# A change to a kernel

A Trainium2 kernel in raw Bass. Each change is traced through the code before it is run; then its result is given, and at the end why.

## The inputs

From the reference program:

~~~python
D_MODEL = 1024
BATCH = 1
SEQ = 512
DEPTH = 2
GRID_W = 64
Q_BLOCK = 128
ROPE_THETA = 10000.0
EPS = 1e-6
GQA_HEADS = 8
GQA_KV_HEADS = 2
GQA_GROUP = GQA_HEADS // GQA_KV_HEADS
GQA_HEAD_DIM = 64
GQA_WIDTH = GQA_HEADS * GQA_HEAD_DIM
GQA_KV_WIDTH = GQA_KV_HEADS * GQA_HEAD_DIM
MLA_HEADS = 8
MLA_Q_RANK = 256
MLA_KV_RANK = 128
MLA_NOPE_DIM = 64
MLA_ROPE_DIM = 32
MLA_V_DIM = 64
MLA_QK_DIM = MLA_NOPE_DIM + MLA_ROPE_DIM
MLA_WIDTH = MLA_HEADS * MLA_V_DIM
MIX_WIDTH = GQA_WIDTH + MLA_WIDTH
IN_SIZES = (GQA_WIDTH, GQA_KV_WIDTH, GQA_KV_WIDTH, MLA_Q_RANK, MLA_KV_RANK + MLA_ROPE_DIM)
IN_WIDTH = sum(IN_SIZES)
IN_OFFSETS = tuple(int(v) for v in np.cumsum(IN_SIZES)[:-1])
MEM_TOKENS = 256
MEM_HEADS = 4
MEM_HEAD_DIM = 128
MEM_WIDTH = MEM_HEADS * MEM_HEAD_DIM
N_EXPERTS = 16
EXPERT_FF = 512
EC_CAPACITY_FACTOR = 2
CHUNK = 64
D_MIX = D_MODEL
A_WIDTH = D_MIX // 4
A_HEADS = 4
A_HEAD_DIM = A_WIDTH // A_HEADS
A_BLOCK = 128
POOL_WINDOWS = (2, 4, 8, 16)
def setup_inputs(seed=0):
    out = dict(first_inputs(seed))
    for name, value in second_inputs(seed + 1).items():
        if name != "x":
            out[name + "_2"] = value
    return out
def setup_inputs(seed=0):
    import zlib
    import numpy as np
    out = dict(_drawn_inputs(seed))
    spreads = {}
    factors = {'ln_mem': 7.04, 'ln_mem_kv': 4.555, 'a_vnorm_g_2': 4.468, 'conv_b_2': 2.714}
    for name, (base, spread) in spreads.items():
        noise = np.random.default_rng([zlib.crc32(name.encode()), seed]).standard_normal(out[name].shape)
        drawn = base * np.exp(spread * noise) if base else spread * noise
        out[name] = __import__('jax').numpy.asarray(drawn.astype(out[name].dtype))
    for name, factor in factors.items():
        out[name] = (out[name] * factor).astype(out[name].dtype)
    return out
~~~

## The kernel

This version passes the check below. Parts that the changes do not touch are left out, as marked.

~~~python
from contextlib import ExitStack
import concourse.bass as bass
from concourse import mybir
F32 = mybir.dt.float32
F32R = mybir.dt.float32r
ALU = mybir.AluOpType
ACT = mybir.ActivationFunctionType
AX = mybir.AxisListType
EPS = 1e-6
KB = 1024
NT = 4
D = 1024
# ... lines 13 to 20 stand in the diff
V2 = dict(norm1=(0, 8), a_vnorm=(8, 2), b_scale=(10, 2), c_norm=(12, 4), norm2=(16, 8),
          conv_w=(24, 132), conv_b=(156, 44))
NV2 = 200
# ... lines 24 to 28 left out
OX, OH, OA, OST, OWH, OWL, OT, OC = (k * KB for k in (0, 16, 48, 136, 160, 172, 184, 196))
# ... lines 30 to 32 left out
    def mark(self, *keys):
        self.n += self.step
        for k in keys:
            self.val[k] = self.n
        return self.sem, self.step
    def point(self, *key):
        self.val[key] = self.n
    def at(self, *key):
        assert not self.strict or key in self.val, key
        return self.sem, self.val.get(key, 0)
# ... lines 43 to 47 left out
    def wait_ge(self, sem, value):
        if self.seen.get(id(sem), 0) < value:
            self.eng.wait_ge(sem, value)
            self.seen[id(sem)] = value
class Dry:
# ... lines 53 to 56 left out
    memset = dma_start = indirect_dma_start = wait_ge = then_inc = same
# ... lines 58 to 60 left out
class Order:
# ... lines 62 to 71 left out
    def do(self, *step):
        self.steps.append(step)
    def take(self):
        b = min((b for b in self.banks if not b["held"]), key=lambda b: b["since"])
        b["held"] = True
        b["n"] += 1
        return b["i"], b["n"] - 1
    def drop(self, u):
        b = self.banks[u[0]]
        assert b["held"] and b["n"] - 1 == u[1]
        self.turn += 1
        b["held"], b["since"] = False, self.turn
# ... lines 84 to 90 left out
    def load(self, after=None):
# ... lines 92 to 130 left out
    def tm(self, src, K, ntile, out, before={}):
# ... lines 132 to 149 left out
    def om(self, src, K, h, out, before={}):
# ... lines 151 to 369 left out
    def memory(self, l):
# ... lines 371 to 382 left out
        def vout(m, u, i):
            self.do("mem_v", l, m, u, i)
# ... lines 385 to 391 stand in the diff
            self.do("mem_q", l, j, u, i)
            self.drop(u)
# ... lines 394 to 437 left out
        def last():
            turn_p(6)
            values(2)
# ... lines 441 to 453 stand in the diff
        self.eload, self.ecur = NS, 0
        def used(i):
            if self.eload < n:
                self.do("eload", l, self.eload, ("chunk", i))
                self.eload += 1
            elif 3 <= i % NS < 3 + NSTAGE:
                self.limit = NCH
                self.load(("echunk", l, i))
        i, u = self.fm(("moe", l), None)
        assert self.split == self.cur == self.limit
        self.do("point", "router", l)
# ... lines 465 to 471 stand in the diff
        u = self.take()
        self.do("lg_turn", l, u)
# ... lines 474 to 486 left out
        xtok(1)
        u = self.take()
# ... lines 489 to 496 stand in the diff
        self.drop(u2)
# ... lines 498 to 527 stand in the diff
                    self.do("expert1", l, j, kc, o, u, a)
                    used(a)
                    used(a + 1)
            self.do("act", l, j, G, U)
            self.drop(G)
            self.drop(U)
        def tact(j):
# ... lines 535 to 553 stand in the diff
                self.do("scatter", l, j, f, u)
                self.do("add", ("e", l, j), f, u, ("scatter", l, j, f))
                self.drop(u)
                if j == 7:
                    self.prep(3 * l + 3, f)
        choose(0)
        turn_x(0)
        for j in range(8):
# ... lines 562 to 579 stand in the diff
    def mixer2(self, l):
        s = ("mix2", l)
# ... lines 582 to 785 left out
def f(ap):
    return ap.bitcast(F32)
class Layout:
    def __init__(self, nc, ps, dram):
        self.ps, self.dram = ps, dram
        n = [0]
        def at(name, off, shape, dt=F32):
            n[0] += 1
            return nc.alloc_sbuf_tensor_at(f"{name}_{n[0]}", shape, dt, offset=B0 + off)
        def A(name, off, shape, dt=F32):
            return at(name, OA + off, shape, dt)
        def T(name, off, shape, dt=F32):
            return at(name, OT + off, shape, dt)
# ... lines 799 to 809 left out
        self.st = at("st", oc, [128, 256])
# ... lines 811 to 820 left out
        self.nsq = [T("nsq0", 0, [128, 512]), T("nsq1", 2 * KB, [128, 512])]
        self.nrow = T("nrow", 8 * KB, [128, 512])
        self.nacc = T("nacc", 10 * KB, [128, 512])
        Rx, Rm = A("Rx", 52 * KB, [128, 512]), T("Rm", 4 * KB, [128, 512])
# ... lines 825 to 827 left out
        self.xt = at("xt", OH, [128, NT, D])
        c0 = self.c0
        self.ident = c0[:, C_ID:C_ID + 128]
# ... lines 831 to 833 left out
        self.iota = c0[:, C_IOTA:C_IOTA + 64]
        self.mhalf = c0[:, C_MH:C_MH + 16]
        self.stage = [at(f"stage{i}", OST + 4 * KB * i, [128, 1024]) for i in range(NSTAGE)]
        self.whi = [at(f"whi{i}", OWH + 4 * KB * i, [128, 1024], F32R) for i in range(NW)]
# ... lines 838 to 854 left out
        self.tmp = [T(f"tmp{i}", 2 * KB * i, [128, 512]) for i in range(6)]
        self.y1h = A("y1h", 8 * KB, [128, 4, 512], F32R)
        self.y1l = A("y1l", 0, [128, 4, 512], F32R)
        self.mq = at("mq", OH, [128, 8, 512])
        self.mk = at("mk", OH + 16 * KB, [128, 8, 512])
        Pr = [A(f"Pr{i}", (32, 42)[i] * KB, [128, 512]) for i in range(2)] + self.tmp[2:4]
        PT = [A(f"PT{i}", (60, 68, 34, 52)[i] * KB, [128, 4, 512]) for i in range(4)]
        self.mx = A("mx", 32 * KB, [128, 2, D])
        self.mj = A("mj", 40 * KB, [128, 2, D])
# ... lines 864 to 868 left out
        self.kT = A("kT", 24 * KB, [128, 4, 256])
        self.mV = A("V", 28 * KB, [128, 2, 512])
# ... lines 871 to 895 stand in the diff
        self.mask = T("mask", 5 * KB, [128, 4, 16])
        self.aff = T("aff", 10 * KB, [128, 4, 16])
        self.posT = T("posT", 10 * KB + 256, [128, 4, 16])
        self.lg = T("lg", 10 * KB + 512, [128, 4, 16])
        self.affr = T("affr", 10 * KB + 768, [128, 4, 8, 8], F32R)
        self.m8 = T("m8", 11 * KB + 768, [16, 8])
        self.lgT = T("lgT", 6 * KB, [16, 512])
# ... lines 903 to 919 left out
        self.xb = [T(f"xb{i}", 2112 * i, [128, 528]) for i in range(2)]
        self.t2 = [T(f"t2{i}", 4224 + 2 * KB * i, [128, 512]) for i in range(3)]
# ... lines 922 to 926 left out
        self.t3 = [T(f"t3{i}", 2 * KB * i, [128, 512]) for i in range(6)]
        self.fg = T("fg", 0, [128, D])
# ... lines 929 to 948 left out
    def expert(self, l, i):
        wg, wu, wd = self.dram["wg"], self.dram["wu"], self.dram["wd"]
# ... lines 951 to 957 left out
        if r < 16:
            kc, s, e = r // 4, r // 2 % 2, r % 2
# ... lines 960 to 980 left out
def vec1(M, l, n, k=0):
    c = l * NV1 + V1[n][0] + k
    return M.vecs[:, c:c + 1]
def vec2(M, l, n, k=0):
# ... lines 985 to 991 left out
def pe_program(eng, S, M, steps):
# ... lines 993 to 1008 left out
    for name, *a in steps:
# ... lines 1010 to 1269 left out
        elif name == "lg_turn":
# ... lines 1271 to 1273 left out
            for m in range(NT):
                t = pe.transpose(o[:, m * 16:(m + 1) * 16], M.lgT[:, m * 128:(m + 1) * 128], M.ident[0:16, 0:16])
            t.then_inc(*S.pe.mark(("lg_turn", l)))
        elif name == "softmax1":
# ... lines 1278 to 1280 left out
            for m in range(NT):
                t = pe.transpose(o[0:16, m * 128:(m + 1) * 128], M.aff[:, m, :], M.ident)
            t.then_inc(*S.pe.mark(("aff_turn", l)))
        elif name == "topk":
# ... lines 1285 to 1287 left out
            for m in range(NT):
                t = pe.transpose(o[:, m * 16:(m + 1) * 16], M.work[:, m * 128:(m + 1) * 128], M.ident[0:16, 0:16])
            t.then_inc(*S.pe.mark(("work_turn", l)))
        elif name == "count":
# ... lines 1292 to 1301 left out
            t.then_inc(*S.pe.mark(("count", l)))
# ... lines 1303 to 1311 left out
        elif name == "xt":
            m, half, u = a
            o = claim(u)
            for i in range(4):
                q.wait_ge(*S.dve.at("x", 9, 4 * half + i))
                t = pe.transpose(o[:, i * 128:(i + 1) * 128], M.x[:, 4 * half + i, m * 128:(m + 1) * 128], M.ident)
            t.then_inc(*S.pe.mark(("xt", m, half)))
        elif name == "gate":
            l, j, u = a
            o = claim(u)
# ... lines 1322 to 1337 stand in the diff
            if kc == 0:
                claim(u)
            w = []
            for e in range(2):
                q.wait_ge(*S.slot[(c + e) % NS].at("e", l, c + e))
                w.append(M.slots[l][(c + e) % NS])
            q.wait_ge(*S.act.at("xin", l, j, kc // 2))
            for kk in range(2):
# ... lines 1346 to 1352 stand in the diff
            l, j, u = a
            o = claim(u)
            q.wait_ge(*S.dve.at("hact", l, j))
            for i in range(4):
                t = pe.transpose(o[:, i * 128:(i + 1) * 128], M.hact[:, i * 128:(i + 1) * 128], M.ident)
            t.then_inc(*S.pe.mark(("tact", l, j)))
        elif name == "expert2":
            l, j, k, hs, Y, c = a
            w = []
            for e in range(2):
                q.wait_ge(*S.slot[(c + e) % NS].at("e", l, c + e))
                w.append(M.slots[l][(c + e) % NS])
            q.wait_ge(*S.act.at("eT", l, j))
            for h in hs:
                if k == 0:
                    claim(Y[h])
                for e in range(2):
                    r = slice(64 * e, 64 * e + 64)
                    t = pe.matmul(M.ps[Y[h][0]][r, :], M.eT[:, k, r], w[e][:, h * 512:(h + 1) * 512],
                                  start=k == 0, stop=k == 3)
            t.then_inc(*S.pe.mark(("e", l, c), ("e", l, c + 1), ("down", l, j), *(("down", l, j, h) for h in hs)))
        elif name == "scatter":
            l, j, i, u = a
            o = claim(u)[:, :]
            q.wait_ge(*S.dve.at("selT", l, j))
# ... lines 1378 to 1385 stand in the diff
            o = claim(u)
            q.wait_ge(*S.act.at("g_sq", l))
# ... lines 1388 to 1391 left out
        elif name == "g_rows":
            l, m, u = a
            o = claim(u)
            for j in range(2):
                q.wait_ge(*S.act.at("gelu_v", l, j))
                t = pe.transpose(o[:, j * 128:(j + 1) * 128], M.v[:, j, m * 128:(m + 1) * 128], M.ident)
# ... lines 1398 to 1422 left out
        elif name == "intra":
            l, h, j, u = a
            p, r = h // 2, slice(64 * (h % 2), 64 * (h % 2) + 64)
# ... lines 1426 to 1456 left out
def act_program(eng, S, M, steps):
    q, ac = Queue(eng), eng
    def copy(o, i, *keys, f=ACT.Copy, **kw):
        return ac.activation(o, i, f, **kw).then_inc(*S.act.mark(*keys))
    for name, *a in steps:
        if name == "point":
            S.act.point("point", *a)
        elif name == "start":
            ac.dma_start(M.c0[:, :], M.dram["c0"]).then_inc(*S.c0.mark(("c0",)))
            ac.dma_start(M.vecs[:, :], M.dram["vecs"]).then_inc(*S.vec.mark(("vec",)))
# ... lines 1467 to 1481 left out
        elif name == "whi":
            i, = a
            q.wait_ge(*S.stage[i % NSTAGE].at("load", i))
# ... lines 1485 to 1491 stand in the diff
            N = ntile * 128
            q.wait_ge(*S.pe.at("point", "attended", l))
# ... lines 1494 to 1529 left out
        elif name == "heads":
# ... lines 1531 to 1533 left out
            for g in range(2):
                r, o = slice(64 * g, 64 * g + 64), slice(64 - 64 * g, 128 - 64 * g)
# ... lines 1536 to 1656 left out
            q.wait_ge(*S.dve.at("lg", l))
            copy(M.lg[:, :, :], M.lg[:, :, :], ("exp", l), f=ACT.Exp)
# ... lines 1659 to 1664 stand in the diff
            copy(o, x, ("xtok", l, m, half), ("free",) + u)
# ... lines 1666 to 1674 stand in the diff
            q.wait_ge(*S.pe.at("gu", l, j, 0))
            if j:
                q.wait_ge(*S.dve.at("hact", l, j - 1))
            q.wait_ge(*S.dve.at("gate", l, j))
            copy(M.th[:, :], M.ps[G[0]][:, :], ("th", l, j), f=ACT.Tanh, scale=M.st[:, 168 + j:169 + j])
        elif name == "tact":
            l, j, u = a
            q.wait_ge(*S.pe.at("tact", l, j))
            if j:
                q.wait_ge(*S.pe.at("down", l, j - 1))
            copy(M.eT[:, :, :], M.ps[u[0]][:, :].rearrange("p (a s) -> p a s", a=4), ("eT", l, j), ("free",) + u)
        elif name == "yout":
# ... lines 1687 to 1695 stand in the diff
            q.wait_ge(*S.dve.at("rs", i))
            all_before(q, S, "mixer2", l)
# ... lines 1698 to 1781 left out
def pool_program(eng, S, M, steps):
    q, gp = Queue(eng), eng
# ... lines 1784 to 1786 left out
    def power(o, n, *keys):
        after_own()
        gp.tensor_tensor(o, o, M.mhalf[:, 0:n], ALU.pow).then_inc(*S.pool.mark(*keys))
    def row_scale(ns, m):
# ... lines 1791 to 1794 left out
        gp.tensor_scalar(o, M.st[:, m:m + 1], EPS, M.st[:, 4 + m:5 + m], ALU.add, ALU.add).then_inc(*S.pool.mark())
# ... lines 1796 to 1798 left out
    for name, *a in steps:
# ... lines 1800 to 1803 left out
        elif name == "prep":
# ... lines 1805 to 1811 left out
            gp.tensor_tensor(M.nacc[:, :], (M.nsq[0] if k == 1 else M.nacc)[:, :], M.nsq[k % 2][:, :], ALU.add).then_inc(
# ... lines 1813 to 1830 left out
        elif name == "head_rot":
# ... lines 1832 to 1837 left out
            gp.tensor_tensor(r, r, M.cosg[:, :], ALU.mult).then_inc(*S.pool.mark(("head_cos", l, tile)))
        elif name == "mk":
            l, p, u, i = a
            for h in (2 * p, 2 * p + 1):
# ... lines 1842 to 1845 left out
                gp.tensor_copy(M.mk[64:128, h, :], M.krope[64:128, :]).then_inc(*S.pool.mark(("mk", l, h)))
        elif name == "y":
            l, g, j, u = a
            if g == 0:
                q.wait_ge(*S.act.at("hi", ("y", l), j))
                after_own()
                gp.tensor_tensor(M.ygl[:, j, :], M.tmp[j % 2][:, :], f(M.ygh[:, j, :]), ALU.subtract).then_inc(
                    *S.pool.mark(("lo", ("y", l), j)))
        elif name == "mem_rows":
            l, = a
            for m in range(2):
# ... lines 1857 to 1859 left out
                gp.tensor_scalar(c, c, EPS, None, ALU.add).then_inc(*S.pool.mark())
                power(c, 1, ("mem_scale", l, m))
        elif name == "softmax0":
# ... lines 1863 to 1865 left out
            gp.memset(M.ones[:, :], 1.0).then_inc(*S.pool.mark(("ones", l)))
        elif name == "fetch":
            l, j = a
# ... lines 1869 to 1879 stand in the diff
            for t in M.xb + M.ps2:
                after_own()
                gp.memset(t[:, 0:16], 0.0).then_inc(*S.pool.mark(("edges", l)))
# ... lines 1883 to 1885 left out
            gp.memset(M.sg[64:128, :, 0:64], 0.0).then_inc(*S.pool.mark(("sg_zero", l)))
# ... lines 1887 to 1894 left out
def sp_program(eng, S, M, steps):
    q, sp = Queue(eng), eng
    for name, *a in steps:
        if name == "start":
            for m in range(NT):
                sp.dma_start(M.xn[:, m, :], M.dram["x"][m * 128:(m + 1) * 128, :]).then_inc(*S.x_in[m].mark(("x_in",)))
        elif name == "load":
            i, after = a
# ... lines 1903 to 1905 left out
            if after:
                q.wait_ge(*S.pe.at("e", *after[1:]))
            sp.dma_start(M.stage[i % NSTAGE][:, :], M.dram["wpk"][i]).then_inc(*S.stage[i % NSTAGE].mark(("load", i)))
        elif name == "start2":
            for i, t in enumerate((M.cosg, M.sing, M.mcs)):
                sp.dma_start(t[:, :], M.dram["rope1"][i]).then_inc(*S.rope.mark(("rope", 0)))
            sp.dma_start(M.lng[:, :], M.dram["fing"][0, 0:1, :].rearrange("a (k p) -> p (a k)", p=128),
                         allow_slow_non_contiguous=True).then_inc(
                *S.fing.mark(("fing", 0)))
        elif name == "mem_load":
            l, = a
            all_before(q, S, "attended", l)
            for m in range(2):
                sp.dma_start(M.mx[:, m, :], M.dram["mem"][m * 128:(m + 1) * 128, :]).then_inc(
                    *S.mem_in[m].mark(("mem", l)))
        elif name == "early":
            l, = a
            all_before(q, S, "memory", l)
            for i in (0, 1, 2, 9, 10, 11, 12):
# ... lines 1925 to 1932 stand in the diff
            elif after[0] == "chunk":
                q.wait_ge(*S.pe.at("e", l, after[1]))
            elif after[0] == "router":
                q.wait_ge(*S.pe.at("point", "router", l))
            elif after[0] == "turned":
# ... lines 1938 to 1940 left out
            sp.dma_start(M.slots[l][i % NS][:, :], M.expert(l, i)).then_inc(*S.slot[i % NS].mark(("e", l, i)))
        elif name == "xstore":
            l, m = a
            for h in range(2):
                q.wait_ge(*S.act.at("xtok", l, m, h))
# ... lines 1946 to 1952 stand in the diff
            l, = a
            all_before(q, S, "mixer2", l)
            s = M.dram["sgu"]
# ... lines 1956 to 1961 left out
            sp.dma_start(M.icnt[:, :, :], M.dram["pool"][:, 0:1024].rearrange("p (h t) -> p h t", h=2)).then_inc(
                *S.pool_in[0].mark(("pool", l)))
            sp.dma_start(M.B64[:, :], M.dram["pool"][:, 1024:1152]).then_inc(*S.pool_in[1].mark(("pool", l)))
            sp.dma_start(M.dt[:, :, :], M.dram["dtab"]).then_inc(*S.dtab.mark(("dtab", l)))
        elif name == "fg_load":
            q.wait_ge(*S.act.at("hi", ("inner", 1), 21))
            q.wait_ge(*S.dve.at("lo", ("inner", 1), 21))
            sp.dma_start(M.fg[:, :], M.dram["fing"][1]).then_inc(*S.fing.mark(("fing", 1)))
        elif name == "final":
            m, = a
            q.wait_ge(*S.dve.at("final", m))
            sp.dma_start(M.dram["out"][m * 128:(m + 1) * 128, :], M.xn[:, m, :]).then_inc(*S.out[m].mark(("out",)))
# ... lines 1974 to 1976 left out
def dve_program(eng, S, M, steps):
    q, ve = Queue(eng), eng
    def tt(o, a, b, op, *keys):
        ve.tensor_tensor(o, a, b, op).then_inc(*S.dve.mark(*keys))
    def stt(o, a, s, b, op0, op1, *keys):
        ve.scalar_tensor_tensor(out=o, in0=a, scalar=s, in1=b, op0=op0, op1=op1).then_inc(*S.dve.mark(*keys))
    def ts(o, a, s1, op0, *keys, s2=None, op1=None):
        if op1 is None:
            ve.tensor_scalar(o, a, s1, None, op0).then_inc(*S.dve.mark(*keys))
        else:
            ve.tensor_scalar(o, a, s1, s2, op0, op1).then_inc(*S.dve.mark(*keys))
    def after_own():
        q.wait_ge(S.dve.sem, S.dve.n)
    def share(kind, l, n):
# ... lines 1991 to 1993 left out
        ts(P, P, M.st[:, c + 3:c + 4], ALU.mult, ("share", kind, l, n))
# ... lines 1995 to 1998 left out
    def mshare(l, d):
# ... lines 2000 to 2003 left out
        for i in range(2):
            P = M.Pr["mem"][d % 2][:, i, :]
            ts(P, P, M.st[:, c + 6 + i:c + 7 + i], ALU.mult, ("mshare", l, d))
    q.wait_ge(*S.c0.at("c0"))
    q.wait_ge(*S.vec.at("vec"))
    for name, *a in steps:
# ... lines 2010 to 2015 left out
        elif name == "low":
# ... lines 2017 to 2021 left out
            stt(lo, M.x[:, k, :], gain(M, *src, k), f(hi), ALU.mult, ALU.subtract, ("lo", src, k))
# ... lines 2023 to 2028 left out
        elif name == "nstat":
            ns, u = a
            q.wait_ge(*S.pe.at("nstat", ns))
            ts(M.st[:, 0:4], M.ps[u[0]][:, 0:4], 1.0 / 1024, ALU.mult, ("nstat", ns), ("free",) + u, s2=EPS, op1=ALU.add)
        elif name == "nstat6":
# ... lines 2034 to 2036 left out
            ts(M.st[:, 0:4], two[:, :, 0], 1.0 / 1024, ALU.mult, ("nstat6", 0), s2=EPS, op1=ALU.add)
# ... lines 2038 to 2042 left out
            ts(M.st[:, 4:8], M.st[:, 4:8], 1.0 / 1024, ALU.mult, ("nstat6", 1), s2=EPS, op1=ALU.add)
            q.wait_ge(*S.pool.at("npow6", 1))
            tt(M.st[:, 8:12], M.st[:, 0:4], M.st[:, 4:8], ALU.mult, ("rows6",))
        elif name == "nrows":
# ... lines 2047 to 2051 left out
            for part, c in ((0, 8), (1, 0)) if ns == 6 else ((0, 0),):
                r = M.nacc if part else M.nrow
                ve.tensor_copy(r[:, :].rearrange("p (a f) -> p a f", a=NT),
                               M.st[:, c:c + NT].unsqueeze(2).to_broadcast([128, NT, 128])).then_inc(
# ... lines 2056 to 2062 left out
        elif name == "wlo":
            i, = a
            q.wait_ge(*S.whi.at("w", i))
            q.wait_ge(*S.stage[i % NSTAGE].at("load", i))
# ... lines 2067 to 2073 stand in the diff
            (s, l), us, ntile, k0 = a
            N = ntile * 128
            for k, u in enumerate(us, k0):
                hi, lo = M.acts[s, l][k]
                q.wait_ge(*S.act.at("hi", (s, l), k))
                stt(lo[:, 0:N], M.ps[u[0]][:, 0:N], gain(M, s, l, k), f(hi[:, 0:N]), ALU.mult, ALU.subtract,
# ... lines 2080 to 2097 left out
        elif name == "lnf":
# ... lines 2099 to 2103 left out
            stt(o, o, M.lng[:, k:k + 1], M.R0[:, :], ALU.mult, ALU.mult, ("lnf", k))
        elif name == "stat":
# ... lines 2106 to 2108 left out
            ts(M.st[:, col:col + NT * n], M.ps[u[0]][:, 0:NT * n], mul, ALU.mult, ("stat", l, tile), ("free",) + u, s2=EPS,
               op1=ALU.add)
        elif name == "oscale":
# ... lines 2112 to 2114 left out
            ts(M.st[:, 16 + 4 * g:20 + 4 * g], M.ps[u[0]][:, 0:4], 1.0 / 512, ALU.mult, ("oscale", l, g), ("free",) + u,
               s2=EPS, op1=ALU.add)
        elif name == "rows":
# ... lines 2118 to 2123 left out
            ve.tensor_copy(r[:, :].rearrange("p (a f) -> p a f", a=NT * n),
                           M.st[:, col:col + NT * n].unsqueeze(2).to_broadcast([128, NT * n, 128 // n])).then_inc(
# ... lines 2126 to 2251 left out
        elif name == "mem_rows":
            l, = a
            for m in range(2):
                q.wait_ge(*S.pool.at("mem_scale", l, m))
                ts(M.mj[:, m, :], M.mx[:, m, :], M.st[:, 12 + m:13 + m], ALU.mult, ("mj", l, m))
            if l == 0:
                ve.tensor_tensor_scan(M.identr[:, :], M.one.to_broadcast([128, 128]), M.ident, 0.0, ALU.mult, ALU.add).then_inc(
# ... lines 2259 to 2262 left out
                stt(M.token[:, :], M.iota[:, 0:4], 128.0, M.st[:, 255:256].to_broadcast([128, 4]), ALU.mult, ALU.subtract)
                ve.tensor_copy(M.identr[:, :], M.ident).then_inc(*S.dve.mark(("token",)))
        elif name == "softmax0":
# ... lines 2266 to 2271 left out
            tt(M.lg[:, :, :], v, M.st[:, 16:20].unsqueeze(2).to_broadcast([128, 4, 16]), ALU.subtract, ("free",) + u)
            after_own()
            q.wait_ge(*S.pool.at("npow", 3 * l + 2))
            tt(M.lg[:, :, :], M.lg[:, :, :], M.st[:, 0:4].unsqueeze(2).to_broadcast([128, 4, 16]), ALU.mult, ("lg", l))
            ve.tensor_tensor_scan(M.upto[:, :], M.one.to_broadcast([128, 128]), M.ident, 0.0, ALU.mult, ALU.add).then_inc(
                *S.dve.mark(("upto", l)))
        elif name == "softmax1":
# ... lines 2279 to 2284 left out
            tt(M.aff[:, :, :], M.lg[:, :, :], M.st[:, 24:28].unsqueeze(2).to_broadcast([128, 4, 16]), ALU.mult, ("aff", l))
        elif name == "topk":
# ... lines 2287 to 2298 left out
            ts(M.mask[:, :, :], M.ps[u2[0]][:, 0:64].rearrange("p (m e) -> p m e", m=4), 0.0, ALU.is_lt, ("mask", l),
               ("free",) + u2)
        elif name == "count":
            l, u = a
            q.wait_ge(*S.pe.at("count", l))
# ... lines 2304 to 2317 stand in the diff
            aff = M.aff[:, :, :].rearrange("p m (j e) -> p (m j) e", e=2)
            rs = M.st[:, 0:4].unsqueeze(2).to_broadcast([128, 4, 8])
            q.wait_ge(*S.dve.at("aff", l))
            ve.tensor_copy(ap[:, :, :, 0], aff).then_inc(*S.dve.mark())
            ts(M.affr[:, :, :, 4], rs, 0.5, ALU.mult)
            ve.tensor_copy(M.affr[:, :, :, 6:8], M.token[:, :].unsqueeze(2).unsqueeze(3).to_broadcast([128, 4, 8, 2])).then_inc(
# ... lines 2324 to 2326 left out
            stt(M.affr[:, :, :, 5], rs, 0.5, f(M.affr[:, :, :, 4]), ALU.mult, ALU.subtract, ("affr", l))
        elif name == "gate":
            l, j, u = a
            o = M.ps[u[0]]
            q.wait_ge(*S.pe.at("gate", l, j))
            ve.tensor_copy(M.idx[:, j:j + 1], o[:, 6:7]).then_inc(*S.dve.mark(("idx", l, j)))
            ve.tensor_copy(M.st[:, 184 + j:185 + j], o[:, 6:7]).then_inc(*S.dve.mark())
            for e in range(2):
                r = slice(64 * e, 64 * e + 64)
# ... lines 2336 to 2339 left out
            ts(M.st[:, 176 + j:177 + j], h, h, ALU.mult, ("gate", l, j), s2=2.0, op1=ALU.mult)
        elif name == "selT":
            l, j = a
            if j == 0:
                q.wait_ge(*S.pe.at("gate", l, 7))
                ts(M.row[:, 0, 0:8], M.iota[:, 0:8], 64.0, ALU.mult, s2=-65.0, op1=ALU.add)
                after_own()
                ve.tensor_copy(M.st[:, 192:200], M.row[:, 0, 0:8]).then_inc(*S.dve.mark())
                after_own()
# ... lines 2349 to 2357 stand in the diff
            q.wait_ge(*S.act.at("th", l, j))
            stt(M.th[:, :], M.th[:, :], 1.0, M.ps[G[0]][:, :], ALU.add, ALU.mult, ("free",) + G)
            after_own()
            q.wait_ge(*S.pe.at("gu", l, j, 1))
            if j:
                q.wait_ge(*S.pe.at("tact", l, j - 1))
            stt(M.hact[:, :], M.th[:, :], M.st[:, 176 + j:177 + j], M.ps[U[0]][:, :], ALU.mult, ALU.mult,
# ... lines 2365 to 2377 stand in the diff
            q.wait_ge(*S.pe.at("g_stat", l))
            ts(M.st[:, 16:20], M.ps[u[0]][:, 0:4], 1.0 / 256, ALU.mult, ("g_stat", l), ("free",) + u, s2=EPS, op1=ALU.add)
        elif name == "g_rows":
# ... lines 2381 to 2383 left out
            ts(M.vtok[:, m, :], M.ps[u[0]][:, 0:256], M.st[:, 16 + m:17 + m], ALU.mult, ("vtok", l, m), ("free",) + u)
        elif name == "g_mix":
# ... lines 2386 to 2388 left out
            stt(M.v[:, j, :].rearrange("p (m t) -> p m t", m=4), M.ps[u[0]][:, :].rearrange("p (m t) -> p m t", m=4),
                vec2(M, l, "a_vnorm", j), M.bias[:, j, :].unsqueeze(1).to_broadcast([128, 4, 128]), ALU.mult, ALU.add,
                ("g_mix", l, j), ("free",) + u)
        elif name == "means":
            l, j = a
            X, w, c = M.xb[j], M.ps2[0], M.ps2[1]
            W = slice(16, 528)
# ... lines 2396 to 2503 left out
        elif name == "final":
# ... lines 2505 to 2508 left out
            stt(M.xn[:, m, :], M.xt[:, m, :], M.st[:, 8 + m:9 + m], M.fg[:, :], ALU.mult, ALU.mult, ("final", m))
def build(nc, x_in, mem_in, wpk, wg, wu, wd, vecs_in, c0_in, rope1_in, rope2_in, dtab_in, pool_in, sgu_in,
          fing_in, out):
    with ExitStack() as ctx:
        sems = []
        def signal(name, step=1):
            s = Signal(ctx.enter_context(nc.semaphore(name)), step)
            sems.append(s)
            return s
        S = Semaphores(signal)
        ps = [ctx.enter_context(nc.psum_tensor(f"ps{i}", [128, 512], F32)) for i in range(8)]
        M = Layout(nc, ps, dict(x=x_in, mem=mem_in, wpk=wpk, wg=wg, wu=wu, wd=wd, vecs=vecs_in, c0=c0_in, rope1=rope1_in,
                                rope2=rope2_in, dtab=dtab_in, pool=pool_in, sgu=sgu_in, fing=fing_in, out=out,
                                xrow=[nc.dram_tensor(f"xrow{l}", (512, D), F32, kind="Internal").ap() for l in range(2)]))
# ... lines 2523 to 2544 left out
class Semaphores:
    def __init__(self, signal):
        self.pe, self.act, self.dve, self.pool = (signal(f"{e}_done") for e in ("pe", "act", "dve", "pool"))
        self.whi, self.wlo = signal("w_high"), signal("w_low")
        self.c0, self.vec = signal("const_in", 16), signal("vecs_in", 16)
        self.x_in = [signal(f"x_in{m}", 16) for m in range(NT)]
        self.out = [signal(f"out{m}", 16) for m in range(NT)]
# ... lines 2552 to 2558 stand in the diff
        self.pool_in = [signal(f"pool_in{m}", 16) for m in range(2)]
def _consts(np):
# ... lines 2561 to 2567 left out
    c0[:, C_RT:C_RT + 128] = R.T
# ... lines 2569 to 2574 left out
    def axial(rot):
        ad = rot // 2
        inv = (np.float32(10000.0) ** (-np.arange(0, ad, 2, dtype=np.float32) / np.float32(ad))).astype(np.float32)
        row, col = (t // 64).astype(np.float32), (t % 64).astype(np.float32)
        return np.concatenate([row[:, None] * inv, col[:, None] * inv], axis=1).astype(np.float32)
    rope1 = np.zeros((3, 128, 512), np.float32)
    a = axial(64).T
    rope1[0] = np.tile(np.cos(a), (4, 1))
    rope1[1] = np.tile(np.sin(a), (4, 1))
    a = axial(32).T
# ... lines 2585 to 2588 left out
    a = (t.astype(np.float32)[:, None] * inv).astype(np.float32).T
# ... lines 2590 to 2685 left out
~~~

## The check

Each version is built for the chip and then run in the instruction-level simulator with its race detector on. The run must end, and the outputs must be finite and agree with the reference within bounds. A version can fail by a data race, a semaphore race, a deadlock, NaN or inf, wrong values, a read of memory that it has not written, or a refusal by the build. The simulator fills memory that was never written with NaN and refuses most reads of bytes that still belong to an earlier tile.

## Change 1, to the kernel above

~~~diff
--- before.py
+++ after.py
@@ -13,8 +13,7 @@
 NSTAGE = 6
 NW = 3
 LAG = 5
-NS = 34
-NX = 2
+NS = 39
 V1 = dict(ln_mix=(0, 8), ln_mem=(8, 8), ln_mem_kv=(16, 8), ln_ffn=(24, 8), qn=(32, 1), kn=(33, 1),
           mla_q=(34, 2), mla_kv=(36, 1), on=(37, 8))
 NV1 = 45
@@ -385,7 +384,7 @@
             self.drop(u)
         self.tm(("memkv", l), 8, 2, vout)
         self.do("point", "mem_kv", l)
-        for i in range(13, 17):
+        for i in range(19, 23):
             self.do("eload", l, i, ("mem_kv",))
         def query(j):
             i, u = self.fm(("mem", l), ns)
@@ -441,13 +440,16 @@
             turn_p(7)
             values(3)
             self.do("point", "mem_done", l)
-            for i in range(17, 25):
+            for i in range(23, 31):
                 self.do("eload", l, i, ("mem_done",))
         self.om(("mo", l), 4, 0, self.residual(3 * l + 2), {1: last})
         self.om(("mo", l), 4, 1, self.residual(3 * l + 2))
         assert self.split == self.limit
         for j in range(NSTAGE):
             self.do("eload", l, 3 + j, ("split", self.limit - NSTAGE + j))
+        self.do("point", "mem_out", l)
+        for j in range(31, 35):
+            self.do("eload", l, j, ("mem_out",))
     def moe(self, l):
         self.do("point", "moe", l)
         n = 192
@@ -465,7 +467,7 @@
         u2 = self.take()
         self.do("nstat", 3 * l + 2, u2)
         self.drop(u2)
-        for j in range(28, 34):
+        for j in range(17, 19):
             self.do("eload", l, j, ("router",))
         self.do("logits", l, u, i)
         self.drop(u)
@@ -489,8 +491,10 @@
         self.do("softmax1", l, u)
         xtok(len(parts))
         self.do("point", "turned", l)
-        for j in range(25, 28):
+        for j in range(35, 38):
             self.do("eload", l, j, ("turned",))
+        for j in range(13, 17):
+            self.do("eload", l, j, ("stored",))
         u2 = self.take()
         self.do("topk", l, u, u2)
         self.drop(u)
@@ -498,30 +502,30 @@
         u2 = self.take()
         self.do("count", l, u2)
         self.drop(u2)
-        def choose(g):
-            self.do("select", l, g)
-            if g == 0:
+        self.do("eload", l, 38, ("count",))
+        def choose(j):
+            self.do("select", l, j)
+            if j == 0:
                 self.do("affr", l)
-            for j in (2 * g, 2 * g + 1):
-                u = self.take()
-                self.do("gate", l, j, u)
-                self.drop(u)
-                if j < NX:
-                    self.do("fetch", l, j)
+            u = self.take()
+            self.do("gate", l, j, u)
+            self.drop(u)
+            if j < 2:
+                self.do("fetch", l, j)
         def turn_x(j):
             for h in range(2):
                 u = self.take()
                 self.do("xT", l, j, h, u)
                 self.drop(u)
-            if j + NX < 8:
-                self.do("fetch", l, j + NX)
+            if 0 < j < 7:
+                self.do("fetch", l, j + 1)
         def gate_up(j):
             G, U = self.take(), self.take()
             for kc in range(4):
                 if kc == 3 and 0 < j:
                     tact(j - 1)
-                if (j, kc) in ((0, 1), (0, 3), (1, 1)):
-                    choose(2 * j + kc // 2 + 1)
+                if 0 < 4 * j + kc < 8:
+                    choose(4 * j + kc)
                 for o, u in enumerate((G, U)):
                     a = self.ecur
                     self.ecur += 2
@@ -535,19 +539,22 @@
             u = self.take()
             self.do("tact", l, j, u)
             self.drop(u)
-        def down(j):
-            Y = [self.take(), self.take()]
-            for hs in (((0,), (1,)) if j == 7 else ((0, 1),)):
-                for k in range(4):
-                    a = self.ecur + 2 * k
-                    self.do("expert2", l, j, k, hs, Y, a)
-                    if 1 in hs:
-                        used(a)
-                        used(a + 1)
+        def down(j, hs=(0, 1)):
+            if 0 in hs:
+                self.Y = [self.take(), self.take()]
+            for k in range(4):
+                a = self.ecur + 2 * k
+                self.do("expert2", l, j, k, hs, self.Y, a)
+                if 1 in hs:
+                    used(a)
+                    used(a + 1)
+            if 1 in hs:
+                self.ecur += 8
                 for h in hs:
-                    self.do("yout", l, j, h, Y[h])
-                    self.drop(Y[h])
-            self.ecur += 8
+                    yout(j, h)
+        def yout(j, h):
+            self.do("yout", l, j, h, self.Y[h])
+            self.drop(self.Y[h])
         def scatter(j):
             for f in range(8):
                 u = self.take()
@@ -562,18 +569,20 @@
             gate_up(j)
             if j < 7:
                 turn_x(j + 1)
+            if j > 1:
+                scatter(j - 2)
             if j:
                 self.do("selT", l, j - 1)
-                if j > 1:
-                    scatter(j - 2)
                 down(j - 1)
         tact(7)
+        self.do("rope_load", l)
+        down(7, (0,))
+        scatter(6)
+        yout(7, 0)
         self.do("selT", l, 7)
-        scatter(6)
-        self.do("rope_load", l)
         for _ in range(2):
             self.do_split()
-        down(7)
+        down(7, (1,))
         self.do_split()
         self.do("point", "experts", l)
         scatter(7)
@@ -871,25 +880,24 @@
         mPr = [A(f"mP{i}", 32 * KB + 2 * KB * i, [128, 2, 256]) for i in range(2)]
         mPT = [A(f"mPT{i}", 36 * KB + 4 * KB * i, [128, 2, 512]) for i in range(3)]
         self.Pr, self.PT = {"mix": Pr, "mem": mPr}, {"mix": PT, "mem": mPT}
-        self.xtk = A("xtk", 0, [128, NT, D])
-        self.Yh = [A(f"Yh{i}", 4 * i * KB, [128, 1024], F32R) for i in range(2)]
-        self.SelT = [A(f"SelT{i}", (8 + 2 * i) * KB, [128, 512], F32R) for i in range(3)]
-        self.row = A("row", 14 * KB, [128, 8, 64])
-        self.Yl = [T(f"Yl{i}", 4 * i * KB, [128, 1024], F32R) for i in range(2)]
-        self.Sel = T("Sel", 0, [128, 4, 256], F32R)
+        self.xtk = at("xtk", OWH, [128, NT, D])
+        self.xin = at("xin", OH, [128, 8, 128])
+        self.hact = at("hact", OH + 4 * KB, [128, 512])
+        self.eT = at("hT", OH + 6 * KB, [128, 4, 128])
+        self.xr = at("xr", OH + 8 * KB, [128, D])
+        self.Yh = at("Yh", OH + 12 * KB, [128, 1024], F32R)
+        self.row = at("row", OH + 28 * KB, [128, 8, 64])
+        self.SelT = at("SelT", OH + 30 * KB, [128, 512], F32R)
+        self.Sel = T("Sel", 4 * KB, [128, 4, 256], F32R)
+        self.Yl = T("Yl", 4 * KB, [128, 1024], F32R)
         self.th = T("th", 8 * KB, [128, 512])
-        self.xin = at("xin", OH, [128, 2, 8, 128])
-        self.hact = at("hact", OH + 8 * KB, [128, 512])
-        self.eT = at("hT", OH + 10 * KB, [128, 4, 128])
-        self.xr = [at(f"xr{i}", OH + (12 + 4 * i) * KB, [128, D]) for i in range(NX)]
         early = [A(f"ws{i}", (64 + 4 * i) * KB, [128, 1024]) for i in range(6)]
-        wq = [A(f"wq{i}", (48 + 4 * i) * KB, [128, 1024]) for i in range(4)]
-        wa = [A(f"wa{i}", (16 + 4 * i) * KB, [128, 1024]) for i in range(8)]
-        wt = [at(f"wt{i}", OH + (20 + 4 * i) * KB, [128, 1024]) for i in range(3)]
+        wa = [A(f"wa{i}", 4 * i * KB, [128, 1024]) for i in range(16)]
         wr = [at(f"wr{i}", OWH + 4 * KB * i, [128, 1024]) for i in range(6)]
+        wt = [at(f"wt{i}", OH + (16 + 4 * i) * KB, [128, 1024]) for i in range(3)] + [T("wt3", 0, [128, 1024])]
         ws = at("ws6", OC + 1408, [128, 1024])
         self.slots = [early[0:3] + [self.stage[(38 * (l + 1) + i) % NSTAGE] for i in range(NSTAGE)] + early[3:] + [ws] +
-                      wq + wa + wt + wr for l in range(2)]
+                      wr + wa[12:] + wa[4:12] + wa[0:4] + wt for l in range(2)]
         self.work = T("work", 2 * KB, [16, 512])
         self.upto = T("upto", 4 * KB, [128, 128])
         self.ones = T("ones", 4 * KB + 512, [128, 128])
@@ -1322,16 +1330,16 @@
             q.wait_ge(*S.dve.at("affr", l))
             r = slice(j % 2 * 128, j % 2 * 128 + 128)
             for m in range(NT):
-                q.wait_ge(*S.dve.at("select", l, j // 2, m))
+                q.wait_ge(*S.dve.at("select", l, j, m))
                 t = pe.matmul(o[:, 0:8], M.Sel[:, m, r], M.affr[:, m, j, :], start=m == 0, stop=m == NT - 1)
             t.then_inc(*S.pe.mark(("gate", l, j)))
         elif name == "xT":
             l, j, h, u = a
             o = claim(u)
-            q.wait_ge(*S.xr[j % NX].at("xr", l, j))
+            q.wait_ge(*S.xr.at("xr", l, j))
             for i in range(4):
                 c = (4 * h + i) * 128
-                t = pe.transpose(o[:, i * 128:(i + 1) * 128], M.xr[j % NX][:, c:c + 128], M.ident)
+                t = pe.transpose(o[:, i * 128:(i + 1) * 128], M.xr[:, c:c + 128], M.ident)
             t.then_inc(*S.pe.mark(("xT", l, j, h)))
         elif name == "expert1":
             l, j, kc, half, u, c = a
@@ -1346,7 +1354,7 @@
                 k = 2 * kc + kk
                 for e in range(2):
                     r = slice(64 * e, 64 * e + 64)
-                    t = pe.matmul(M.ps[u[0]][r, :], M.xin[:, j % 2, k, r], w[e][:, kk * 512:(kk + 1) * 512],
+                    t = pe.matmul(M.ps[u[0]][r, :], M.xin[:, k, r], w[e][:, kk * 512:(kk + 1) * 512],
                                   start=k == 0, stop=k == 7)
             t.then_inc(*S.pe.mark(("e", l, c), ("e", l, c + 1), ("gu", l, j, half)))
         elif name == "tact":
@@ -1378,8 +1386,8 @@
             q.wait_ge(*S.act.at("Yh", l, j, i // 4))
             q.wait_ge(*S.dve.at("Yl", l, j, i // 4))
             c = slice(i * 128, i * 128 + 128)
-            pe.matmul(o, M.Yh[j % 2][:, c], M.SelT[j % 3][:, :], start=True, stop=False)
-            t = pe.matmul(o, M.Yl[j % 2][:, c], M.SelT[j % 3][:, :], start=False, stop=True)
+            pe.matmul(o, M.Yh[:, c], M.SelT[:, :], start=True, stop=False)
+            t = pe.matmul(o, M.Yl[:, c], M.SelT[:, :], start=False, stop=True)
             t.then_inc(*S.pe.mark(("scatter", l, j, i)))
         elif name == "g_stat":
             l, u = a
@@ -1485,7 +1493,7 @@
             if i >= NW:
                 q.wait_ge(*S.pe.at("w", i - NW))
             if i in (38, 76):
-                q.wait_ge(*S.pe.at("e", i // 38 - 1, 169))
+                q.wait_ge(*S.pe.at("e", i // 38 - 1, 174))
             ac.activation(M.whi[i % NW][:, :], M.stage[i % NSTAGE][:, :], ACT.Copy).then_inc(*S.whi.mark(("w", i)))
         elif name == "feat":
             (s, l), us, ntile, k0 = a
@@ -1659,6 +1667,7 @@
         elif name == "xtok":
             l, m, half, u = a
             q.wait_ge(*S.pe.at("xtok", l, m, half))
+            q.wait_ge(*S.pe.at("point", "router", l))
             all_before(q, S, "moe", l)
             o = M.xtk[:, m, half * 512:half * 512 + 512].rearrange("p (c k r) -> p c k r", c=2, k=2)
             x = M.ps[u[0]][:, :].rearrange("p (c r k) -> p c k r", c=2, k=2)
@@ -1666,9 +1675,9 @@
         elif name == "xT":
             l, j, h, u = a
             q.wait_ge(*S.pe.at("xT", l, j, h))
-            if j > 1:
-                q.wait_ge(*S.pe.at("gu", l, j - 2, 1))
-            copy(M.xin[:, j % 2, 4 * h:4 * h + 4, :], M.ps[u[0]][:, :].rearrange("p (k s) -> p k s", k=4),
+            if j:
+                q.wait_ge(*S.pe.at("gu", l, j - 1, 1))
+            copy(M.xin[:, 4 * h:4 * h + 4, :], M.ps[u[0]][:, :].rearrange("p (k s) -> p k s", k=4),
                  ("xin", l, j, h), ("free",) + u)
         elif name == "act":
             l, j, G, U = a
@@ -1687,9 +1696,9 @@
             l, j, h, u = a
             q.wait_ge(*S.pe.at("down", l, j, h))
             q.wait_ge(*S.dve.at("gate", l, j))
-            if j > 1:
-                q.wait_ge(*S.pe.at("scatter", l, j - 2, 7))
-            copy(M.Yh[j % 2][:, h * 512:(h + 1) * 512], M.ps[u[0]][:, :], ("Yh", l, j, h),
+            if j:
+                q.wait_ge(*S.pe.at("scatter", l, j - 1, 7))
+            copy(M.Yh[:, h * 512:(h + 1) * 512], M.ps[u[0]][:, :], ("Yh", l, j, h),
                  scale=M.st[:, 160 + j:161 + j])
         elif name == "gelu_v":
             l, j, u, i = a
@@ -1869,11 +1878,11 @@
             q.wait_ge(*S.dve.at("idx", l, j))
             for m in range(NT):
                 q.wait_ge(*S.xrow[m].at("xrow", l))
-            if j >= NX:
-                q.wait_ge(*S.pe.at("xT", l, j - NX, 1))
-            gp.indirect_dma_start(M.xr[j % NX][:, :], None, M.dram["xrow"][l][:, :],
+            if j:
+                q.wait_ge(*S.pe.at("xT", l, j - 1, 1))
+            gp.indirect_dma_start(M.xr[:, :], None, M.dram["xrow"][l][:, :],
                                   bass.IndirectOffsetOnAxis(M.idx[:, j:j + 1], 0)).then_inc(
-                *S.xr[j % NX].mark(("xr", l, j)))
+                *S.xr.mark(("xr", l, j)))
         elif name == "m2_zero":
             l, = a
             q.wait_ge(*S.pe.at("nturn", 6 + 2 * l, int(l == 0)))
@@ -1925,8 +1934,13 @@
                 sp.dma_start(M.slots[l][i][:, :], M.expert(l, i)).then_inc(*S.slot[i].mark(("e", l, i)))
         elif name == "eload":
             l, i, after = a
-            if after[0] in ("mem_kv", "mem_done"):
+            if after[0] in ("mem_kv", "mem_done", "mem_out"):
                 q.wait_ge(*S.pe.at("point", after[0], l))
+            elif after[0] == "count":
+                q.wait_ge(*S.pe.at("count", l))
+            elif after[0] == "stored":
+                for m in range(NT):
+                    q.wait_ge(*S.xrow[m].at("xrow", l))
             elif after[0] == "split":
                 q.wait_ge(*S.whi.at("w", after[1]))
                 q.wait_ge(*S.wlo.at("w", after[1]))
@@ -1946,7 +1960,7 @@
             sp.dma_start(M.dram["xrow"][l][m * 128:(m + 1) * 128, :], M.xtk[:, m, :]).then_inc(*S.xrow[m].mark(("xrow", l)))
         elif name == "rope_load":
             l, = a
-            q.wait_ge(*S.pe.at("e", l, 182))
+            q.wait_ge(*S.pe.at("e", l, 168))
             for i, t in enumerate((M.cosg, M.sing)):
                 sp.dma_start(t[:, :], M.dram[("rope1", "rope2")[l]][i]).then_inc(*S.rope.mark(("rope", l + 1)))
         elif name == "m2_load":
@@ -2067,7 +2081,7 @@
             if i >= NW:
                 q.wait_ge(*S.pe.at("w", i - NW))
             if i in (38, 76):
-                q.wait_ge(*S.pe.at("e", i // 38 - 1, 169))
+                q.wait_ge(*S.pe.at("e", i // 38 - 1, 174))
             ve.tensor_tensor(M.wlo[i % NW][:, :], M.stage[i % NSTAGE][:, :], f(M.whi[i % NW][:, :]),
                              ALU.subtract).then_inc(*S.wlo.mark(("w", i)))
         elif name == "feat":
@@ -2304,14 +2318,15 @@
             tt(M.posT[:, :, :], M.ps[u[0]][:, 0:64].rearrange("p (m e) -> p m e", m=4), M.mask[:, :, :], ALU.mult,
                ("posT", l), ("free",) + u)
         elif name == "select":
-            l, g = a
+            l, j = a
             q.wait_ge(*S.dve.at("posT", l))
-            if g:
-                q.wait_ge(*S.pe.at("gate", l, 2 * g - 1))
+            if j > 1:
+                q.wait_ge(*S.pe.at("gate", l, j - 2))
             for m in range(NT):
-                pb = M.posT[:, m, 4 * g:4 * g + 4].unsqueeze(2).to_broadcast([128, 4, 64])
-                tt(M.Sel[:, m, :].rearrange("p (e s) -> p e s", e=4), pb,
-                   M.iota.unsqueeze(1).to_broadcast([128, 4, 64]), ALU.is_equal, ("select", l, g, m))
+                pb = M.posT[:, m, 2 * j:2 * j + 2].unsqueeze(2).to_broadcast([128, 2, 64])
+                r = slice(j % 2 * 128, j % 2 * 128 + 128)
+                tt(M.Sel[:, m, r].rearrange("p (e s) -> p e s", e=2), pb,
+                   M.iota.unsqueeze(1).to_broadcast([128, 2, 64]), ALU.is_equal, ("select", l, j, m))
         elif name == "affr":
             l, = a
             ap = M.affr[:, :, :, 0:4].rearrange("p m j (e n) -> p (m j) e n", n=2)
@@ -2349,9 +2364,9 @@
                 tt(M.row[:, :, :], M.iota.unsqueeze(1).to_broadcast([128, 8, 64]),
                    M.st[:, 192:200].unsqueeze(2).to_broadcast([128, 8, 64]), ALU.add)
                 after_own()
-            if j > 2:
-                q.wait_ge(*S.pe.at("scatter", l, j - 3, 7))
-            ts(M.SelT[j % 3][:, :], M.row[:, :, :].rearrange("p a b -> p (a b)"), M.st[:, 184 + j:185 + j], ALU.is_equal,
+            if j:
+                q.wait_ge(*S.pe.at("scatter", l, j - 1, 7))
+            ts(M.SelT[:, :], M.row[:, :, :].rearrange("p a b -> p (a b)"), M.st[:, 184 + j:185 + j], ALU.is_equal,
                ("selT", l, j))
         elif name == "act":
             l, j, G, U = a
@@ -2365,13 +2380,13 @@
                 ("hact", l, j), ("free",) + U)
         elif name == "yout":
             l, j, h, u = a
-            if j > 1:
-                q.wait_ge(*S.pe.at("scatter", l, j - 2, 7))
+            if j:
+                q.wait_ge(*S.pe.at("scatter", l, j - 1, 7))
             if j == 0:
                 q.wait_ge(*S.pe.at("gate", l, 7))
             o = slice(h * 512, (h + 1) * 512)
             q.wait_ge(*S.act.at("Yh", l, j, h))
-            stt(M.Yl[j % 2][:, o], M.ps[u[0]][:, :], M.st[:, 160 + j:161 + j], f(M.Yh[j % 2][:, o]), ALU.mult,
+            stt(M.Yl[:, o], M.ps[u[0]][:, :], M.st[:, 160 + j:161 + j], f(M.Yh[:, o]), ALU.mult,
                 ALU.subtract, ("Yl", l, j, h), ("free",) + u)
         elif name == "g_stat":
             l, u = a
@@ -2552,7 +2567,7 @@
         self.stage = [signal(f"stage_in{i}", 16) for i in range(NSTAGE)]
         self.slot = [signal(f"expert_in{i}", 16) for i in range(NS)]
         self.xrow = [signal(f"rows_out{m}", 16) for m in range(NT)]
-        self.xr = [signal(f"rows_in{i}", 16) for i in range(NX)]
+        self.xr = signal("rows_in", 16)
         self.rope, self.fing, self.dtab = signal("rope_in", 16), signal("fing_in", 16), signal("dtab_in", 16)
         self.mem_in = [signal(f"mem_in{m}", 16) for m in range(2)]
         self.sgu = [signal(f"sgu_in{m}", 16) for m in range(3)]
~~~

### Trace

1. Hunks in order:
 - Constants: `NS` 34→39, `NX` dropped.
 - memory: slots 19–22 load after "mem_kv", 23–30 after "mem_done"; new point "mem_out" loads 31–34.
 - moe: "router" loads 17–18, "turned" 35–37, "stored" 13–16, "count" 38.
 - `choose` goes one pair at a time; fetches, `down`, `yout` and the tail are reordered.
 - Layout: `xtk` to OWH; `xin`, `hact`, `eT`, `xr`, `Yh`, `row`, `SelT` in OH; `Sel` and `Yl` at OT+4 KiB; slot list rebuilt.
 - PE, ACT, Pool, SP, DVE: single-buffer indices and waits; chunk limits 169→174 and 182→168; `S.xr` becomes one semaphore.

2. Does the slot list have 39 entries, each loaded first where its bytes are free? 3 early + 6 stage + 3 early + ws = 0–12; `wr` 13–18; `wa[12:]` 19–22; `wa[4:12]` 23–30; `wa[0:4]` 31–34; `wt` 35–38. First loads cover 0,1,2,9–12 (early), 3–8 (split), then every other index once. Slots 19–22 are OA+48..64 KiB and 23–30 are OA+16..48 KiB, the same bytes under the same waits as the old `wq` and `wa`. The count closes at 39.

3. Slots 31–34 cover OA+0..16 KiB. They wait for the PE point recorded after both `om(("mo", l), ...)` calls. PE matmuls complete in program order by the Trainium skill's tensor page, so mo operands are read by then. The old `xtk` held those bytes from the moe point onward, which fits. The location of the mo operands is on left-out lines; nothing printed puts another live reader there.

4. `xtk` covers OWH+0..16 KiB, meaning whi0–2 and wlo0. Can `xtok` overwrite weights still in use? The new `q.wait_ge(*S.pe.at("point", "router", l))` follows the last weight matmul, which itself needed the whi and wlo writes. Slots 17–18 are OWH+16..24 KiB, disjoint from `xtk`, and also wait for router. Slots 13–16 overlay `xtk` and wait for all four `S.xrow[m]`, so the stores have landed. The stores are on the same SP queue, issued with `xtok`, and `xtok(len(parts))` precedes the "stored" loads. No cycle there: neither the xtok transposes nor the row stores need a slot.

5. Are the constants 174 and 168 the last uses? 192 = 4·39 + 36, so the last round begins at chunk 156. Slots 13–18 end at 169–174 and slot 12 at 168. Chunk order: gate_up(0) 0–15, gate_up(1) 16–31, down(0) 32–39, ..., gate_up(7) 160–175, down(6) 176–183, down(7) 184–191. Splits 38 and 76 come after gate_up(7) on the order list and wait for 174, which is the last use of every OWH/OWL slot. `rope_load` waits for 168, the old 182 being slot 12 (182 = 5·34+12), so the same region is released.

6. Does `used` keep chunk i paired with chunk i+39? `eload` starts at 39 and grows once per `used`, and `used` runs in ascending i; `down(7, (0,))` skips it because 1 is not in `hs`, and `down(7, (1,))` makes the calls. used(152) loads 191. Chunks 159–164, slots 3–8, then trigger six stage loads, matching `stage[(38*(l+1)+i) % NSTAGE]`. This holds.

7. Slot 38, OT+0..4 KiB, overlays `work` at OT+2..4 KiB. It waits for PE "count", after PE's work_turn. Its chunks are 38, 77, 116, 155; `prep` later writes `nsq` there from x after scatter(7), far behind chunk 155 on PE. Closed.

8. `Sel` at OT+4..8 KiB overlays `upto`, `ones`, `mask` and `lgT`. The first `select` waits for DVE "posT", which came after PE count and read `mask`. `lgT` was read in lg_turn, earlier on PE. The Trainium skill warns that DVE issue order does not make a same-engine dependency safe; the explicit semaphore wait on posT covers it. `Yl` takes the same bytes: at j=0 it waits for PE gate 7, the last reader of `Sel`.

9. `choose`: condition `0 < 4*j+kc < 8` gives 1, 2, 3 in gate_up(0) and 4–7 in gate_up(1). `select` j writes half `j%2*128` after gate j−2; j=7 uses posT columns 14:16 and half 1. Operand shapes are [128,2,64] on all three sides. PE `gate` waits for ("select", l, j, m), the same key. Good.

10. `xr`: fetch(0) from choose(0); fetch(1) in choose(1), after turn_x(0), waiting for xT(0,1). turn_x(1) issues fetch(2), up to turn_x(6) issuing fetch(7); each is issued once. On `S.xr` only one DMA is in flight, since fetch j waits for xT(j−1), which waited for load j−1. That meets the skill's warning about two DMAs sharing a semaphore. Closed.

11. `xin`: ACT for j waits for gu(j−1,1), and turn_x(j) follows gate_up(j−1) on PE. No cycle.

12. Can single `Yh`, `Yl`, `SelT` deadlock? j=1: selT 0, down 0, yout 0 with no wait on scatter. j=2: scatter(0), then selT 1, down 1, yout 1 waiting for scatter(0,7), already ahead on PE. j=7: scatter(5), selT 6, down 6. Tail: down(7,(0,)), scatter(6), yout(7,0), selT 7, splits, down(7,(1,)), yout(7,1), scatter(7). Each wait points to an earlier PE step. tact(7) needs down(6), also earlier. Banks: two Y held plus one scatter bank, out of eight.

13. OH bytes: xin 0–4, hact 4–6, eT 6–8, xr 8–12, Yh 12–16, wt 16–28, row 28–30, SelT 30–32 KiB; disjoint. Is anything overwritten while scatter(7) still reads `Yh` and `SelT`? Printed `prep` work goes to `nacc` in OT. Where mix2 operands live, and whether they are written early, is on left-out lines. `row` is rebuilt at j=0 of each layer after gate 7, so it is written before its first read.

14. Forecast. Slots, limits and waits agree with each other throughout, and no fault is shown. The riskiest access is `xtk` over the weight buffers, closed by the router wait and the "stored" loads; the residual doubt is OH during scatter(7). A pass is expected.

Verdict before the run: it passes the check (chance of passing: 81 in 100).

### Result

The version passed the check.

## Why change 1 passed

A near version deadlocked:

~~~text
DeadlockException: Deadlock detected!
simulate(): machine quiescent with 52 timeline(s) still parked — deadlock:
  core 0 I-12805: parked on SemWait { wait: SyncWait { sync_type: semaphore, id: 100, ant_name: Some("pe_done"), wait_mode: sem_ge_imm, wait_value: Some(467), wait_reg: None }, receive_overhead_ns: 8 }
  core 0 I-16268: parked on SemWait { wait: SyncWait { sync_type: semaphore, id: 100, ant_name: Some("pe_done"), wait_mode: sem_ge_imm, wait_value: Some(467), wait_reg: None }, receive_overhead_ns: 11 }
[cut]
~~~

From that version to this one:

~~~diff
--- before.py
+++ after.py
@@ -549,9 +549,11 @@
                     used(a)
                     used(a + 1)
-            for h in hs:
-                self.do("yout", l, j, h, self.Y[h])
-                self.drop(self.Y[h])
             if 1 in hs:
                 self.ecur += 8
+                for h in hs:
+                    yout(j, h)
+        def yout(j, h):
+            self.do("yout", l, j, h, self.Y[h])
+            self.drop(self.Y[h])
         def scatter(j):
             for f in range(8):
@@ -577,4 +579,5 @@
         down(7, (0,))
         scatter(6)
+        yout(7, 0)
         self.do("selT", l, 7)
         for _ in range(2):
~~~

The easiest break was the tail, where expert pair 7's first half overtakes `scatter(6)`. With a single `Yh` and `Yl`, both ACT and DVE wait in `yout`, before they write, with `q.wait_ge(*S.pe.at("scatter", l, j - 1, 7))`, which for j = 7 means the last matmul of `scatter(6)`.

The near version recorded `yout` inside `down`, so `down(7, (0,))` placed it ahead of `scatter(6)` on ACT and DVE. At that point `self.Y` covers two of the eight PSUM banks. That leaves six for eight scatter outputs, so PE must reuse a bank, or take `Y[0]` after `yout` frees it. The body of `add` is not printed, but it reads PSUM. The Trainium skill bars Pool and DMA from PSUM, so the reader is ACT or DVE, behind the parked `yout`. PE then cannot finish `scatter(6)`.

The message fits: I-12805 and I-16268 both park on `pe_done` >= 467. They are likely the ACT and DVE `yout`; the message does not name them.

Here `scatter(6)` precedes `yout(7, 0)`, and `down` calls `yout` only `if 1 in hs`. The deciding rule comes from the code: a wait must not stand, on its engine's queue, ahead of work the awaited matmul needs.

The trace in hindsight. The forecast was right. Step 12 decided it: it walked the tail and found `scatter(6)` ahead of `yout(7,0)`. Recounted values hold: 156 + 18 = 174, 156 + 12 = 168, and the OH ranges are disjoint as stated; the OT tiles share bytes under the waits that steps 7 and 8 name.

Apart from a bank count, step 12 tested only that each wait points to an earlier PE step. It left unsaid that the adds emptying scatter banks must also stand ahead of `yout` on their engine; the printed order satisfies this.

Steps 3 and 13 rested on left-out lines (mo operands, mixer operands), and step 4 partly on the unprinted `xtok` body. The pass settles these doubts for the simulator, including OH during `scatter(7)`; none was run on a chip.

To carry over. When a double buffer becomes single and a half of the next step is moved ahead of the old consumer, check on each evacuating engine's queue that the new overwrite, with its wait, comes after the PSUM evacuations the awaited matmuls need. Count the banks left for those matmuls.
